# A change to a kernel

A Trainium2 kernel in Tile. Each change is traced through the code before it is run; then its result is given, and at the end why.

## The inputs

From the reference program:

~~~python
D_MODEL = 1024
BATCH = 1
SEQ = 512
DEPTH = 1
N_MEM = 256
XATTN_HEADS = 4
XATTN_HEAD_DIM = D_MODEL // XATTN_HEADS
D_FF = 2816
GLA_HEADS = 4
GLA_DK = 64
GLA_DV = 128
GLA_KEY_W = GLA_HEADS * GLA_DK
GLA_VAL_W = GLA_HEADS * GLA_DV
GATE_RANK = 16
GATE_TAU = 16.0
CHUNK = 64
CONV_W = 512
CONV_K = 3
D_MIX = GLA_VAL_W + CONV_W
EPS = 1e-6
IN_SPLITS = (GLA_KEY_W, GLA_KEY_W, GLA_VAL_W, GLA_VAL_W, GATE_RANK, GATE_RANK,
             CONV_W, CONV_W, CONV_W)
D_IN = sum(IN_SPLITS)
kernel_name = "hybrid_gla_shortconv_macaron_memxattn"
_drawn_inputs = setup_inputs
def setup_inputs(seed: int = 0) -> dict:
    key = jax.random.key(seed)
    ks = iter(jax.random.split(key, 40))
    def dense(shape, fan_in):
        return jax.random.normal(next(ks), shape, jnp.float32) * (fan_in ** -0.5)
    def gain(shape):
        return 1.0 + 0.02 * jax.random.normal(next(ks), shape, jnp.float32)
    def small(shape, scale=0.02, offset=0.0):
        return offset + scale * jax.random.normal(next(ks), shape, jnp.float32)
    L = DEPTH
    return {
        "x": jax.random.normal(next(ks), (BATCH, SEQ, D_MODEL), jnp.float32),
        "mem": jax.random.normal(next(ks), (BATCH, N_MEM, D_MODEL), jnp.float32),
        "ffn1_norm": gain((L, D_MODEL)),
        "ffn1_w_gate": dense((L, D_MODEL, D_FF), D_MODEL),
        "ffn1_w_up": dense((L, D_MODEL, D_FF), D_MODEL),
        "ffn1_w_down": dense((L, D_FF, D_MODEL), D_FF),
        "mix_norm": gain((L, D_MODEL)),
        "w_in": dense((L, D_MODEL, D_IN), D_MODEL),
        "gate_fwd_w": dense((L, GATE_RANK, GLA_KEY_W), GATE_RANK),
        "gate_fwd_b": small((L, GLA_KEY_W), 0.5, 1.0),
        "gate_bwd_w": dense((L, GATE_RANK, GLA_KEY_W), GATE_RANK),
        "gate_bwd_b": small((L, GLA_KEY_W), 0.5, 1.0),
        "gla_norm": gain((L, GLA_VAL_W)),
        "conv_w": dense((L, CONV_K, CONV_W), CONV_K),
        "conv_b": small((L, CONV_W)),
        "w_out": dense((L, D_MIX, D_MODEL), D_MIX),
        "xattn_norm": gain((L, D_MODEL)),
        "mem_norm": gain((L, D_MODEL)),
        "xattn_w_q": dense((L, D_MODEL, D_MODEL), D_MODEL),
        "xattn_w_kv": dense((L, D_MODEL, 2 * D_MODEL), D_MODEL),
        "xattn_w_o": dense((L, D_MODEL, D_MODEL), D_MODEL),
        "ffn2_norm": gain((L, D_MODEL)),
        "ffn2_w_gate": dense((L, D_MODEL, D_FF), D_MODEL),
        "ffn2_w_up": dense((L, D_MODEL, D_FF), D_MODEL),
        "ffn2_w_down": dense((L, D_FF, D_MODEL), D_FF),
        "final_norm": gain((D_MODEL,)),
    }
def setup_inputs(seed=0):
    import zlib
    import numpy as np
    out = dict(_drawn_inputs(seed))
    spreads = {}
    factors = {'ffn1_norm': 4.826,
     'gate_bwd_w': 2.696,
     'gla_norm': 8.0,
     'conv_b': 5.562,
     'xattn_norm': 8.0,
     'mem_norm': 8.0,
     'ffn2_norm': 8.0,
     'final_norm': 2.805}
    for name, (base, spread) in spreads.items():
        noise = np.random.default_rng([zlib.crc32(name.encode()), seed]).standard_normal(out[name].shape)
        drawn = base * np.exp(spread * noise) if base else spread * noise
        out[name] = __import__('jax').numpy.asarray(drawn.astype(out[name].dtype))
    for name, factor in factors.items():
        out[name] = (out[name] * factor).astype(out[name].dtype)
    return out
~~~

## The kernel

This version passes the check below.

~~~python
from contextlib import ExitStack
import concourse.bass as bass
import concourse.tile as tile
from concourse import mybir
from concourse.masks import make_identity
from concourse._compat import with_exitstack
F32 = mybir.dt.float32
F32R = mybir.dt.float32r
I32 = mybir.dt.int32
AF = mybir.ActivationFunctionType
ALU = mybir.AluOpType
AX = mybir.AxisListType
P = 128
T = 512
D = 1024
KD = D // P
DFF = 2816
KF = DFF // P
NM = 256
EPS = 1e-6
H = 4
NCH = 8
WARM = 10
AHEAD = 150
@with_exitstack
def layer_kernel(ctx: ExitStack, tc: tile.TileContext, t: dict, outT: bass.AP):
    nc = tc.nc
    const = ctx.enter_context(tc.tile_pool(name="const", bufs=1))
    resid = ctx.enter_context(tc.tile_pool(name="resid", bufs=1))
    wpool = ctx.enter_context(tc.tile_pool(name="wpool", bufs=2))
    act = ctx.enter_context(tc.tile_pool(name="act", bufs=1))
    tmp = ctx.enter_context(tc.tile_pool(name="tmp", bufs=2))
    small = ctx.enter_context(tc.tile_pool(name="small", bufs=2))
    psum = ctx.enter_context(tc.tile_pool(name="psum", bufs=8, space=bass.MemoryType.PSUM))
    def after(later, earlier):
        tc.add_manual_dep(later.ins, earlier.ins.name,
                          mybir.DependencyInfo(mybir.DependencyClass.NoSync, mybir.DependencyReason.DATA),
                          reason="order of the activation tables")
    def bank(name):
        return psum.tile([P, T], F32, tag="bank", name=name)
    def big(name, dt=F32):
        return act.tile([P, T], dt, tag="big", name=name, bufs=44)
    def unit(src, n, name):
        raw = wpool.tile([P, n], F32, tag="raw", name=f"raw_{name}", bufs=4)
        hi = wpool.tile([P, n], F32R, tag="whi", name=f"whi_{name}", bufs=3)
        lo = wpool.tile([P, n], F32R, tag="wlo", name=f"wlo_{name}", bufs=3)
        if src is not None:
            with tc.high_priority(AHEAD):
                nc.sync.dma_start(raw, src)
                wsplit(raw, hi, lo, slice(0, n))
            return hi, lo
        return raw, hi, lo
    def wsplit(raw, hi, lo, c):
        nc.scalar.activation(hi[:, c], raw[:, c], AF.Copy)
        nc.vector.tensor_tensor(lo[:, c], raw[:, c], hi[:, c].bitcast(F32), ALU.subtract)
    def mm3(ps, whi, wlo, xhi, xlo, start, stop):
        nc.tensor.matmul(ps, lhsT=whi, rhs=xhi, start=start, stop=False)
        nc.tensor.matmul(ps, lhsT=whi, rhs=xlo, start=False, stop=False)
        nc.tensor.matmul(ps, lhsT=wlo, rhs=xhi, start=False, stop=stop)
        tick()
    pend = []
    def tick():
        if pend:
            pend.pop(0)()
    def flush():
        while pend:
            pend.pop(0)()
    def mm_cols(ps, w, x, ks, first=True, last=True, tok=slice(0, T)):
        whi, wlo = w
        for n, (kw, kx) in enumerate(ks):
            c = slice(kw * P, (kw + 1) * P)
            mm3(ps, whi[:, c], wlo[:, c], x[kx][0][:, tok], x[kx][1][:, tok],
                first and n == 0, last and n == len(ks) - 1)
    ALL = [(k, k) for k in range(KD)]
    ones = const.tile([P, P], F32, name="ones")
    nc.gpsimd.memset(ones, 1.0)
    mhalf = const.tile([P, 4], F32, name="mhalf")
    nc.gpsimd.memset(mhalf, -0.5)
    first_table = small.tile([P, 4], F32, tag="warm", name="first_table", bufs=1)
    nc.scalar.activation(first_table, mhalf, AF.Silu)
    wps = bank("warm")
    for i in range(WARM):
        nc.tensor.matmul(wps[:, 0:P], lhsT=ones, rhs=ones, start=(i == 0), stop=(i == WARM - 1))
    onesr = const.tile([P, P], F32R, name="onesr")
    nc.scalar.activation(onesr, ones, AF.Copy)
    ident = const.tile([P, P], F32, name="ident")
    make_identity(nc, ident)
    gains = const.tile([P, 6, KD], F32, name="gains")
    headc = const.tile([P, 2 * H], F32, name="headc")
    convc = const.tile([P, 4, 4], F32, name="convc")
    G1, GMIX, GXA, GMEM, G2, GFIN = range(6)
    x = [resid.tile([P, T], F32, name=f"x{d}") for d in range(KD)]
    xs = [(resid.tile([P, T], F32R, name=f"xh{d}"), resid.tile([P, T], F32R, name=f"xl{d}"))
          for d in range(KD)]
    def split(src, hi, lo):
        nc.scalar.activation(hi, src, AF.Copy)
        nc.vector.tensor_tensor(lo, src, hi.bitcast(F32), ALU.subtract)
    def scaled_split(src, g, hi, lo):
        nc.scalar.activation(hi, src, AF.Copy, scale=g)
        nc.vector.scalar_tensor_tensor(lo, src, g, hi.bitcast(F32), ALU.mult, ALU.subtract)
    def rstd_tok(sq, n, width, name):
        ps = bank(f"rt_{name}")
        r = small.tile([P, n], F32, tag="rt", name=f"r_{name}", bufs=3)
        def one(i, m):
            nc.tensor.matmul(ps[:, i:i + 1], lhsT=sq[m][:, i * P:(i + 1) * P], rhs=ones[:, 0:1],
                             start=(i == 0 and m == 0), stop=(i == n - 1 and m == len(sq) - 1), skip_group_check=True)
        def rest():
            ms = small.tile([P, n], F32, tag="ms", name=f"ms_{name}")
            nc.vector.tensor_scalar(ms, ps[:, 0:n], 1.0 / width, EPS, ALU.mult, ALU.add)
            nc.gpsimd.tensor_tensor(r, ms, mhalf[:, 0:n], ALU.pow)
        todo = [[lambda i=i, m=m: one(i, m) for i in range(n)] for m in range(len(sq))]
        todo[-1].append(rest)
        return r, todo
    def spread(r, n, name, parts=2):
        flush()
        if parts == 1:
            ps = bank(f"sp_{name}")[:, 0:n * P]
            dg = tmp.tile([P, T], F32, tag="sq", name=f"dg_{name}", bufs=2)[:, 0:n * P]
            nc.vector.tensor_tensor(dg.rearrange("p (i c) -> p i c", c=P), ident.unsqueeze(1).broadcast_to([P, n, P]),
                                    r.unsqueeze(2).broadcast_to([P, n, P]), ALU.mult)
            nc.tensor.matmul(ps, lhsT=ones, rhs=dg, start=True, stop=True)
            return ps
        ps = bank(f"sp_{name}")[:, 0:n * P]
        rh = small.tile([P, n], F32R, tag="rh", name=f"rh_{name}")
        rl = small.tile([P, n], F32R, tag="rl", name=f"rl_{name}")
        nc.vector.tensor_copy(rh, r)
        nc.vector.tensor_tensor(rl, r, rh.bitcast(F32), ALU.subtract)
        for m, part in enumerate((rh, rl)):
            dg = tmp.tile([P, T], F32R, tag="sq", name=f"dg_{name}{m}", bufs=2)[:, 0:n * P]
            nc.vector.tensor_tensor(dg.rearrange("p (i c) -> p i c", c=P), ident.unsqueeze(1).broadcast_to([P, n, P]),
                                    part.bitcast(F32).unsqueeze(2).broadcast_to([P, n, P]), ALU.mult)
            nc.tensor.matmul(ps, lhsT=onesr, rhs=dg, start=(m == 0), stop=(m == 1))
        return ps
    class Norm:
        def __init__(self, gi, name):
            self.gi, self.name = gi, name
            self.ssq = tmp.tile([P, T], F32, tag="ssq", name=f"ssq_{name}", bufs=1)
        def scale(self, d):
            if self.gi != GFIN:
                scaled_split(x[d], gains[:, self.gi, d:d + 1], xs[d][0], xs[d][1])
        def square(self, d):
            if d == 0:
                nc.scalar.activation(self.ssq, x[d], AF.Square)
            else:
                sq = tmp.tile([P, T], F32, tag="sq", name=f"sq_{self.name}{d}", bufs=2)
                nc.scalar.activation(sq, x[d], AF.Square)
                nc.gpsimd.tensor_tensor(self.ssq, self.ssq, sq, ALU.add)
        def add(self, d):
            self.scale(d)
            self.square(d)
        def tok(self):
            self.r, todo = rstd_tok([self.ssq], 4, D, self.name)
            pend.extend(todo[0])
            return self.r
        def rows(self):
            ps = spread(self.r, 4, self.name)
            rstd = tmp.tile([P, T], F32, tag="rstd", name=f"rstd_{self.name}", bufs=1)
            nc.scalar.copy(rstd, ps)
            return rstd
    DOWN = ((0, 8), (8, 15), (15, KF))
    def first_units(wgu, norm):
        g, u = unit(None, D, "ga0"), unit(None, D, "ua0")
        for k in range(0, KD, 2):
            c = slice(k * P, (k + 2) * P)
            for d in (k, k + 1):
                nc.sync.dma_start(x[d], t["xT"][d * P:(d + 1) * P, :])
                if d == k:
                    nc.sync.dma_start(g[0][:, c], wgu[0, 0][:, c])
                else:
                    nc.sync.dma_start(u[0][:, c], wgu[0, 1][:, c])
        for k in range(0, KD, 2):
            c = slice(k * P, (k + 2) * P)
            norm.scale(k)
            wsplit(*g, c)
            wsplit(*u, c)
            norm.scale(k + 1)
        return g[1:], u[1:]
    def ffn(wgu, wd, norm, nxt, name, first=None):
        hs = []
        rstd = None
        def finish(f, pg, pu):
            a = tmp.tile([P, T], F32, tag="fa", name=f"fa_{name}{f}")
            nc.vector.tensor_tensor(a, pg, rstd, ALU.mult)
            s = tmp.tile([P, T], F32, tag="fs", name=f"fs_{name}{f}")
            nc.scalar.activation(s, a, AF.Silu)
            b = tmp.tile([P, T], F32, tag="fb", name=f"fb_{name}{f}")
            nc.vector.tensor_tensor(b, pu, rstd, ALU.mult)
            h = tmp.tile([P, T], F32, tag="fh", name=f"fh_{name}{f}")
            nc.gpsimd.tensor_tensor(h, s, b, ALU.mult)
            hh, hl = big(f"hh_{name}{f}", F32R), big(f"hl_{name}{f}", F32R)
            split(h, hh, hl)
            hs.append((hh, hl))
        waiting = []
        wait = 1 if first is None else 2
        for f in range(KF):
            pg, pu = bank(f"pg_{name}{f}"), bank(f"pu_{name}{f}")
            if f == 0 and first is not None:
                g, u = first
                for k in range(KD):
                    mm_cols(pg, g, xs, [(k, k)], k == 0, k == KD - 1)
                    mm_cols(pu, u, xs, [(k, k)], k == 0, k == KD - 1)
                for d in range(KD):
                    norm.square(d)
            else:
                if f == wait:
                    norm.tok()
                mm_cols(pg, unit(wgu[f, 0], D, f"g{name}{f}"), xs, ALL)
                flush()
                mm_cols(pu, unit(wgu[f, 1], D, f"u{name}{f}"), xs, ALL)
                if f == wait:
                    rstd = norm.rows()
            waiting.append((f, pg, pu))
            if rstd is not None:
                for w in waiting:
                    finish(*w)
                waiting = []
        for d in range(KD):
            us = [unit(wd[d, :, k0 * P:k1 * P], (k1 - k0) * P, f"d{name}{d}{k0}") for k0, k1 in DOWN]
            if nxt is None and d == KD - 1:
                finale(us, hs)
                return
            ps = bank(f"pd_{name}{d}")
            for u, (k0, k1) in zip(us, DOWN):
                mm_cols(ps, u, hs, [(k - k0, k) for k in range(k0, k1)], k0 == 0, k1 == KF)
            nc.vector.scalar_tensor_tensor(x[d], ps, 0.5, x[d], ALU.mult, ALU.add)
            (nxt or nf).add(d)
    def finale(us, hs):
        last = KD - 1
        half = T // 2
        toks = [slice(i * half, (i + 1) * half) for i in range(2)]
        sq = [tmp.tile([P, T], F32, tag="sq", name=f"sq_f{i}", bufs=2)[:, 0:half] for i in range(2)]
        parts = [rstd_tok([nf.ssq[:, tok], sq[i]], half // P, D, f"f{i}") for i, tok in enumerate(toks)]
        for i, tok in enumerate(toks):
            y = [tmp.tile([P, T], F32, tag=("fa", "fb", "fs", "fh")[d], name=f"y{d}_{i}") for d in range(KD // 2)]
            def gain(d, tok=tok, y=y):
                nc.scalar.activation(y[d // 2][:, (d % 2) * half:(d % 2 + 1) * half], x[d][:, tok], AF.Copy,
                                     scale=gains[:, GFIN, d:d + 1])
            def out(i=i, tok=tok, y=y):
                ps = spread(parts[i][0], half // P, f"f{i}", 1)
                for d in range(KD // 2):
                    nc.vector.tensor_tensor(y[d].rearrange("p (e c) -> p e c", c=half),
                                            y[d].rearrange("p (e c) -> p e c", c=half),
                                            ps.unsqueeze(1).broadcast_to([P, 2, half]), ALU.mult)
                    nc.sync.dma_start(outT[2 * d * P:2 * (d + 1) * P, tok].rearrange("(e p) c -> p e c", p=P),
                                      y[d].rearrange("p (e c) -> p e c", c=half))
            for d in range(last):
                gain(d)
            ps = bank(f"pd_f{i}")[:, 0:half]
            if i == 0:
                pend.extend([lambda: None] * 10 + parts[0][1][0] + parts[1][1][0])
            for u, (k0, k1) in zip(us, DOWN):
                mm_cols(ps, u, hs, [(k - k0, k) for k in range(k0, k1)], k0 == 0, k1 == KF, tok)
            nc.vector.scalar_tensor_tensor(x[last][:, tok], ps, 0.5, x[last][:, tok], ALU.mult, ALU.add)
            nc.vector.tensor_tensor(sq[i], x[last][:, tok], x[last][:, tok], ALU.mult)
            gain(last)
            if i == 0:
                pend.extend([lambda: None] * 3 + parts[0][1][1] + [lambda: None] * 7 + [out])
            else:
                flush()
                for f in parts[1][1][1]:
                    f()
                out()
    nc.scalar.dma_start(gains, t["gains"])
    n1 = Norm(G1, "n1")
    first = first_units(t["w1gu"], n1)
    nmix = Norm(GMIX, "nmix")
    ffn(t["w1gu"], t["w1d"], n1, nmix, "a", first)
    win = t["win"]
    NP = H // 2
    DIRS = range(2)
    nc.sync.dma_start(headc, t["headc"])
    nc.sync.dma_start(convc, t["convc"])
    gbias = const.tile([P, 2 * NP], F32, name="gbias")
    for r in DIRS:
        for hh in range(2):
            nc.sync.dma_start(gbias[hh * 64:(hh + 1) * 64, r * NP:(r + 1) * NP],
                              t["headc"][r * 64:(r + 1) * 64, hh:H:2])
    gatew = big("gatew")[0:32, :]
    for r in DIRS:
        nc.sync.dma_start(gatew[:, r * NP * P:(r + 1) * NP * P].rearrange("p (h c) -> p h c", c=64),
                          t["gatew"].rearrange("p (h r c) -> p r h c", r=2, c=64)[:, r])
    gh, gl = big("gh", F32R)[0:32, :], big("gl", F32R)[0:32, :]
    split(gatew, gh, gl)
    mraw = [big(f"mraw{i}") for i in range(KD // 2)]
    for i in range(KD // 2):
        nc.sync.dma_start(mraw[i], t["memT"][i])
    mf = const.tile([P, P], F32, name="mf")
    mb = const.tile([P, P], F32, name="mb")
    nc.gpsimd.memset(mf, 1.0)
    nc.gpsimd.memset(mb, 1.0)
    nc.gpsimd.affine_select(mf, mf, pattern=[[1, P]], compare_op=ALU.is_ge, fill=0.0, base=0, channel_multiplier=-1)
    nc.gpsimd.affine_select(mb, mb, pattern=[[-1, P]], compare_op=ALU.is_ge, fill=0.0, base=0, channel_multiplier=1)
    nc.gpsimd.memset(mf[0:64, 64:128], 0.0)
    nc.gpsimd.memset(mb[64:128, 0:64], 0.0)
    rst = [big(f"rst{r}") for r in DIRS]
    for r, first_of in enumerate((0, 63)):
        nc.gpsimd.memset(rst[r], 1.0)
        nc.gpsimd.memset(rst[r][:, first_of:T:64], 0.0)
    VK = {0: (256, 4), 1: (288, 3)}
    vps = {}
    def vz(part, at=None, then=None):
        width, per = VK[part]
        for i in range(4):
            if part == 0:
                if i % 2 == 0:
                    vb = bank(f"vps0{i}")
                vps[0, i] = vb[:, (i % 2) * width:(i % 2 + 1) * width]
            else:
                vps[1, i] = bank(f"vps1{i}")[:, 0:width]
        for j, src in enumerate(win[f"v{part}"]):
            n = min(per, KD - j * per)
            whi, wlo = unit(src[:, 0:n * width], n * width, f"wv{part}{j}")
            for kk in range(n):
                k = j * per + kk
                if k == at:
                    then()
                c = slice(kk * width, (kk + 1) * width)
                for i in range(4):
                    tk = slice(i * P, (i + 1) * P)
                    st = k == 0 and (part == 1 or i % 2 == 0)
                    for m, (xv, wv) in enumerate(((0, whi), (0, wlo), (1, whi))):
                        nc.tensor.matmul(vps[part, i], lhsT=xs[k][xv][:, tk], rhs=wv[:, c], start=st and m == 0,
                                         stop=(k == KD - 1 and m == 2), skip_group_check=True)
                    tick()
    vz(1, 4, nmix.tok)
    rtok = nmix.r
    v = [big(f"v{i}") for i in range(4)]
    zn = small.tile([P, 4, 32], F32, tag="zn", name="zn", bufs=1)
    flush()
    for i in range(4):
        nc.vector.tensor_scalar_mul(zn[:, i, :], vps[1, i][:, 256:288], rtok[:, i:i + 1])
    rstd = nmix.rows()
    for i in range(4):
        nc.vector.tensor_scalar_mul(v[i][:, 256:512], vps[1, i][:, 0:256], rtok[:, i:i + 1])
    q2 = [big(f"q2_{j}") for j in range(NP)]
    k2 = [big(f"k2_{j}") for j in range(NP)]
    def qk(dst, key, j, sc, between=None):
        ps = bank(f"{key}ps{j}")
        w = unit(win[key][j], D, f"w{key}{j}")
        mm_cols(ps, w, xs, ALL[:4], True, False)
        if between:
            between()
        mm_cols(ps, w, xs, ALL[4:], False, True)
        nc.vector.scalar_tensor_tensor(dst[j], ps, sc, rstd, ALU.mult, ALU.mult)
    zh = tmp.tile([32, T], F32R, tag="fa", name="zh")
    zl = tmp.tile([32, T], F32R, tag="fa", name="zl")
    def turn_z():
        zps = bank("zps")
        for i in range(4):
            nc.tensor.transpose(zps[0:32, i * P:(i + 1) * P], zn[:, i, :], ident)
        nc.scalar.copy(zh, zps[0:32, :])
        nc.vector.tensor_tensor(zl, zps[0:32, :], zh.bitcast(F32), ALU.subtract)
    GT = [(r, j) for j in range(NP) for r in DIRS]
    lgs, ts, lns = {}, {}, []
    def gates():
        for r, j in GT:
            ps = bank(f"gps{r}{j}")
            n = r * NP + j
            c = slice(n * P, (n + 1) * P)
            mm3(ps, gh[:, c], gl[:, c], zh, zl, True, True)
            ta = big(f"ta{r}{j}")
            nc.scalar.activation(ta, ps, AF.Abs, bias=gbias[:, n:n + 1])
            mn = big(f"mn{r}{j}")
            nc.vector.tensor_scalar(mn, ps, gbias[:, n:n + 1], 0.0, ALU.add, ALU.min)
            lgs[r, j] = mn
            ts[r, j] = ta
        exps = [nc.scalar.activation(ts[g], ts[g], AF.Exp, scale=-1.0) for g in GT]
        lns.extend(nc.scalar.activation(ts[g], ts[g], AF.Ln, bias=1.0) for g in GT)
        for ln in lns:
            for e in exps:
                after(ln, e)
        for g in GT:
            nc.vector.tensor_tensor(lgs[g], lgs[g], ts[g], ALU.subtract)
    qk(q2, "q", 0, 0.125, turn_z)
    qk(q2, "q", 1, 0.125, gates)
    qin, kin, kst, dec = {}, {}, {}, {}
    def gate(r, j):
        bc, lg = ts[r, j], lgs[r, j]
        if r == 0:
            nc.vector.tensor_tensor_scan(bc, rst[0], lg, 0.0, ALU.mult, ALU.add)
        else:
            nc.vector.tensor_tensor_scan(bc[:, ::-1], rst[1][:, ::-1], lg[:, ::-1], 0.0, ALU.mult, ALU.add)
        last_of = 63 if r == 0 else 0
        blh = small.tile([P, NCH], F32, tag="bl", name=f"bl{r}{j}", bufs=4)
        nc.vector.tensor_copy(blh, bc[:, last_of:T:64])
        nc.vector.tensor_tensor(lg.rearrange("p (n c) -> p n c", c=64), blh.unsqueeze(2).broadcast_to([P, NCH, 64]),
                                bc.rearrange("p (n c) -> p n c", c=64), ALU.subtract)
        dh = small.tile([P, NCH], F32, tag="dec", name=f"dec{r}{j}", bufs=4)
        e1 = big(f"e1{r}{j}")
        e = nc.scalar.activation(e1, bc, AF.Exp, scale=1.0 / 16.0)
        for ln in lns:
            after(e, ln)
        nc.scalar.activation(lg, lg, AF.Exp, scale=1.0 / 16.0)
        nc.scalar.activation(bc, bc, AF.Exp, scale=-1.0 / 16.0)
        nc.scalar.activation(dh, blh, AF.Exp, scale=1.0 / 16.0)
        dec[r, j] = dh
        nc.vector.tensor_tensor(lg, k2[j], lg, ALU.mult)
        kst[r, j] = lg
        nc.gpsimd.tensor_tensor(bc, k2[j], bc, ALU.mult)
        kin[r, j] = bc
        nc.gpsimd.tensor_tensor(e1, q2[j], e1, ALU.mult)
        qin[r, j] = e1
    qk(k2, "k", 0, 1.0)
    qk(k2, "k", 1, 1.0)
    gate(0, 0)
    vz(0)
    for i in range(4):
        nc.vector.tensor_scalar_mul(v[i][:, 0:256], vps[0, i], rtok[:, i:i + 1])
    gate(1, 0)
    ROWS = [slice(0, 64), slice(64, 128)]
    sr = []
    mixed = [None] * KD
    def gla(j):
        Ss = {}
        def S(r, rows, n):
            return Ss[r][n // 4][rows, (n % 4) * P:(n % 4 + 1) * P]
        for r in DIRS:
            tp = bank(f"tp{r}{j}")
            for i in range(4):
                nc.tensor.transpose(tp[:, i * P:(i + 1) * P], kst[r, j][:, i * P:(i + 1) * P], ident)
            kn = big(f"kn{r}{j}")
            nc.scalar.copy(kn, tp)
            Ss[r] = [big(f"S{r}{j}{i}") for i in range(2)]
            order = list(range(NCH)) if r == 0 else list(range(NCH))[::-1]
            nc.gpsimd.memset(S(r, slice(0, P), order[0]), 0.0)
            yield
            dS = [bank(f"dS{r}{j}{i}") for i in range(2)]
            for n in order:
                tk = ROWS[n % 2]
                for hh in range(2):
                    h = 2 * j + hh
                    nc.tensor.matmul(dS[n % 2][ROWS[hh], (n // 2) * P:(n // 2 + 1) * P],
                                     lhsT=kn[tk, (n // 2) * P + hh * 64:(n // 2) * P + (hh + 1) * 64],
                                     rhs=v[n // 2][tk, h * P:(h + 1) * P],
                                     start=n in order[:2], stop=n in order[-2:], skip_group_check=True)
            def ds(n):
                return dS[n % 2][:, (n // 2) * P:(n // 2 + 1) * P]
            full = slice(0, P)
            nc.vector.tensor_copy(S(r, full, order[1]), ds(order[0]))
            for a, b in zip(order[1:], order[2:]):
                nc.vector.scalar_tensor_tensor(S(r, full, b), S(r, full, a), dec[r, j][:, a:a + 1], ds(a),
                                               ALU.mult, ALU.add)
            yield
        aps = [[bank(f"ap{j}{hh}{r}") for r in DIRS] for hh in range(2)]
        for i in range(4):
            c = slice(i * P, (i + 1) * P)
            for r in DIRS:
                for hh in range(2):
                    nc.tensor.matmul(aps[hh][r][:, c], lhsT=kin[r, j][ROWS[hh], c], rhs=qin[r, j][ROWS[hh], c],
                                     start=(i == 0), stop=(i == 3), skip_group_check=True)
        atts = []
        for hh in range(2):
            att = big(f"att{j}{hh}")
            nc.gpsimd.memset(att, 0.0)
            def put(mask, src):
                nc.vector.copy_predicated(att.rearrange("p (i c) -> p i c", c=P),
                                          mask.bitcast(I32).unsqueeze(1).broadcast_to([P, 4, P]),
                                          src.rearrange("p (i c) -> p i c", c=P))
            put(mb, aps[hh][1])
            both = big(f"both{j}{hh}")
            nc.vector.tensor_tensor(both, aps[hh][0], att, ALU.add)
            put(mf, both)
            atts.append(att)
        yield
        ops = [bank(f"ops{j}{hh}") for hh in range(2)]
        for hh in range(2):
            h = 2 * j + hh
            for i in range(4):
                c = slice(i * P, (i + 1) * P)
                nc.tensor.matmul(ops[hh][:, c], lhsT=v[i][:, h * P:(h + 1) * P], rhs=atts[hh][:, c],
                                 start=(i == 0), stop=False, skip_group_check=True)
        for n in range(NCH):
            c = slice(n * 64, (n + 1) * 64)
            for r in DIRS:
                for hh in range(2):
                    nc.tensor.matmul(ops[hh][:, c], lhsT=S(r, ROWS[hh], n), rhs=qin[r, j][ROWS[hh], c],
                                     start=False, stop=(n == NCH - 1 and r == 1), skip_group_check=True)
        os, sqs = [], []
        for hh in range(2):
            sq = big(f"osq{j}{hh}")
            nc.scalar.activation(sq, ops[hh], AF.Square)
            o = big(f"o{j}{hh}")
            nc.vector.tensor_copy(o, ops[hh])
            os.append(o)
            sqs.append(sq)
        yield
        rs = []
        for hh in range(2):
            r_, todo = rstd_tok([sqs[hh]], 4, P, f"o{j}{hh}")
            pend.extend(todo[0])
            rs.append(r_)
        yield
        for hh in range(2):
            nc.gpsimd.tensor_tensor(os[hh], os[hh], sr[2 * j + hh], ALU.mult)
        for hh in range(2):
            h = 2 * j + hh
            ps = spread(rs[hh], 4, f"o{h}")
            nc.vector.scalar_tensor_tensor(os[hh], os[hh], headc[:, H + h:H + h + 1], ps, ALU.mult, ALU.mult)
            ah, al = big(f"ah{h}", F32R), big(f"al{h}", F32R)
            split(os[hh], ah, al)
            mixed[h] = (ah, al)
            yield
    rstd2 = big("rstd2")
    nc.vector.tensor_tensor(rstd2, rstd, rstd, ALU.mult)
    def conv(j):
        cps = bank(f"cps{j}")
        mm_cols(cps, unit(win["c"][j], D, f"wc{j}"), xs, ALL)
        cs = tmp.tile([P, T], F32, tag="fa", name=f"cs{j}")
        nc.vector.tensor_tensor(cs, cps, rstd2, ALU.mult)
        yield
        xps = bank(f"xps{j}")
        mm_cols(xps, unit(win["x"][j], D, f"wx{j}"), xs, ALL)
        u = tmp.tile([P, T], F32, tag="fh", name=f"u{j}")
        nc.vector.tensor_tensor(u, xps, cs, ALU.mult)
        cv = tmp.tile([P, T], F32, tag="fb", name=f"cv{j}")
        nc.scalar.activation(cv, u, AF.Identity, scale=convc[:, j, 1:2], bias=convc[:, j, 3:4])
        nc.vector.scalar_tensor_tensor(cv[:, 1:T], u[:, 0:T - 1], convc[:, j, 0:1], cv[:, 1:T], ALU.mult, ALU.add)
        nc.vector.scalar_tensor_tensor(cv[:, 0:T - 1], u[:, 1:T], convc[:, j, 2:3], cv[:, 0:T - 1], ALU.mult, ALU.add)
        nc.gpsimd.tensor_tensor(cv, cv, rstd, ALU.mult)
        yield
        bps = bank(f"bps{j}")
        mm_cols(bps, unit(win["b"][j], D, f"wb{j}"), xs, ALL)
        bs = tmp.tile([P, T], F32, tag="fs", name=f"bs{j}")
        nc.vector.tensor_tensor(bs, bps, cv, ALU.mult)
        ch, cl = big(f"ch{j}", F32R), big(f"cl{j}", F32R)
        split(bs, ch, cl)
        mixed[4 + j] = (ch, cl)
        yield
    mem = {}
    def mem_squares():
        mssq = big("mssq")
        nc.scalar.activation(mssq, mraw[0], AF.Square)
        for i in range(1, KD // 2):
            sq = tmp.tile([P, T], F32, tag="sq", name=f"msq{i}", bufs=2)
            nc.scalar.activation(sq, mraw[i], AF.Square)
            nc.vector.tensor_tensor(mssq, mssq, sq, ALU.add)
        r_, todo = rstd_tok([mssq[:, 0:NM], mssq[:, NM:2 * NM]], 2, D, "mem")
        for part in todo:
            pend.extend(part)
        mem["r"] = r_
    def mem_rows():
        mem["rows"] = big("mr")[:, 0:NM]
        nc.scalar.copy(mem["rows"], spread(mem["r"], 2, "mem"))
    ms = []
    def mem_split(d):
        raw = mraw[d // 2][:, (d % 2) * NM:(d % 2 + 1) * NM]
        f = tmp.tile([P, T], F32, tag="fa", name=f"mf{d}")[:, 0:NM]
        nc.vector.scalar_tensor_tensor(f, raw, gains[:, GMEM, d:d + 1], mem["rows"], ALU.mult, ALU.mult)
        m2 = big(f"mem{d}", F32R)
        split(f, m2[:, 0:NM], m2[:, NM:2 * NM])
        ms.append(m2)
    def evict_split(ps, hi, lo):
        nc.scalar.activation(hi, ps, AF.Copy)
        nc.vector.tensor_tensor(lo, ps, hi.bitcast(F32), ALU.subtract)
    mk = []
    def mem_keys():
        for n in range(KD):
            ps = bank(f"mkps{n}")
            whi, wlo = unit(t["wk"][n], D, f"wk{n}")
            for k in range(KD):
                c = slice(k * P, (k + 1) * P)
                mm3(ps[:, 0:NM], whi[:, c], wlo[:, c], ms[k][:, 0:NM], ms[k][:, NM:2 * NM], k == 0, k == KD - 1)
            m2 = big(f"mk{n}", F32R)
            evict_split(ps[:, 0:NM], m2[:, 0:NM], m2[:, NM:2 * NM])
            mk.append(m2)
            yield
    mv = []
    def mem_values():
        mvp = [[bank(f"mvp{i}{c}") for c in range(2)] for i in range(2)]
        for k in range(KD):
            whi, wlo = unit(t["wv"][k], D, f"wmv{k}")
            for i in range(2):
                for c in range(2):
                    cs = slice(c * T, (c + 1) * T)
                    mh, ml = ms[k][:, i * P:(i + 1) * P], ms[k][:, NM + i * P:NM + (i + 1) * P]
                    nc.tensor.matmul(mvp[i][c], lhsT=mh, rhs=whi[:, cs], start=(k == 0), stop=False)
                    nc.tensor.matmul(mvp[i][c], lhsT=mh, rhs=wlo[:, cs], start=False, stop=False)
                    nc.tensor.matmul(mvp[i][c], lhsT=ml, rhs=whi[:, cs], start=False, stop=(k == KD - 1))
                    tick()
            if k < KD - 1:
                yield
        for i in range(2):
            row = []
            for c in range(2):
                vh, vl = big(f"mvh{i}{c}", F32R), big(f"mvl{i}{c}", F32R)
                evict_split(mvp[i][c], vh, vl)
                row.append((vh, vl))
            mv.append(row)
        yield
    def silu_r():
        for h in range(H):
            rps = bank(f"rps{h}")
            mm_cols(rps, unit(win["r"][h], D, f"wr{h}"), xs, ALL)
            a = tmp.tile([P, T], F32, tag="fa", name=f"ra{h}")
            nc.vector.tensor_tensor(a, rps, rstd, ALU.mult)
            s = big(f"rs{h}")
            nc.scalar.activation(s, a, AF.Silu)
            sr.append(s)
            yield
    def chain(gens):
        for g in gens:
            yield from g
    g0, g1 = gla(0), gla(1)
    cv = chain(conv(j) for j in range(4))
    rr, kk = silu_r(), mem_keys()
    next(cv)
    next(g0)
    next(cv)
    next(g0)
    gate(0, 1)
    next(g0)
    next(cv)
    next(g0)
    gate(1, 1)
    next(cv)
    next(g0)
    mem_squares()
    next(cv)
    next(g0)
    mem_rows()
    next(cv)
    for h in range(H):
        next(rr)
        if h == 0:
            next(g1)
        if h == 1:
            next(g1)
            next(g1)
        if h == 2:
            next(g1)
        mem_split(2 * h)
        mem_split(2 * h + 1)
    next(g0)
    next(kk)
    next(g1)
    next(kk)
    next(g0)
    next(g0)
    next(kk)
    next(g1)
    next(cv)
    next(g1)
    next(cv)
    next(cv)
    next(g1)
    next(g1)
    for _ in cv:
        pass
    for _ in kk:
        pass
    for _ in mem_values():
        pass
    def project(w, src, order, nxt, name):
        for d in range(KD):
            ps = bank(f"pp_{name}{d}")
            mm_cols(ps, unit(w[d], D, f"{name}{d}"), src, order)
            nc.vector.tensor_tensor(x[d], ps, x[d], ALU.add)
            nxt.add(d)
    nxa = Norm(GXA, "nxa")
    project(t["wout"], mixed, [(i, (i + 4) % KD) for i in range(KD)], nxa, "wo")
    sc = small.tile([P, 4], F32, tag="sc", name="sc", bufs=1)
    qx = []
    def queries(n):
        ps = bank(f"qxps{n}")
        mm_cols(ps, unit(t["wq"][n], D, f"wq{n}"), xs, ALL)
        qh, ql = big(f"qxh{n}", F32R), big(f"qxl{n}", F32R)
        nc.scalar.activation(qh, ps, AF.Copy)
        nc.vector.tensor_tensor(ql, ps, qh.bitcast(F32), ALU.subtract)
        qx.append((qh, ql))
    p_t = {}
    def scores(h):
        pe2 = [big(f"pe{h}{i}") for i in range(2)]
        p_t[h] = [pe2[i // 2][:, (i % 2) * NM:(i % 2 + 1) * NM] for i in range(4)]
        for i in range(4):
            sp = bank(f"sp{h}{i}")
            tk = slice(i * P, (i + 1) * P)
            for j in range(2):
                n = 2 * h + j
                kh, kl = mk[n][:, 0:NM], mk[n][:, NM:2 * NM]
                nc.tensor.matmul(sp[:, 0:NM], lhsT=qx[n][0][:, tk], rhs=kh, start=(j == 0), stop=False)
                nc.tensor.matmul(sp[:, 0:NM], lhsT=qx[n][0][:, tk], rhs=kl, start=False, stop=False)
                nc.tensor.matmul(sp[:, 0:NM], lhsT=qx[n][1][:, tk], rhs=kh, start=False, stop=(j == 1))
            pe = p_t[h][i]
            mx = small.tile([P, 1], F32, tag="mx", name=f"mx{h}{i}", bufs=4)
            nc.vector.reduce_max(mx, sp[:, 0:NM], AX.X)
            nb = small.tile([P, 1], F32, tag="nb", name=f"nb{h}{i}", bufs=4)
            nc.vector.scalar_tensor_tensor(nb, mx, -1.0, sc[:, i:i + 1], ALU.mult, ALU.mult)
            sm = small.tile([P, 1], F32, tag="sm", name=f"sm{h}{i}", bufs=4)
            nc.scalar.activation(pe, sp[:, 0:NM], AF.Exp, scale=sc[:, i:i + 1], bias=nb, accum_out=sm)
            ri = small.tile([P, 1], F32, tag="ri", name=f"ri{h}{i}", bufs=4)
            nc.vector.reciprocal(ri, sm)
            nc.vector.tensor_scalar_mul(pe, pe, ri)
    pts = {}
    def turn(h):
        pts[h] = []
        for m in range(2):
            tp = bank(f"xtp{h}{m}")
            for i in range(4):
                nc.tensor.transpose(tp[:, i * P:(i + 1) * P], p_t[h][i][:, m * P:(m + 1) * P], ident)
            ph, pl = big(f"pth{h}{m}", F32R), big(f"ptl{h}{m}", F32R)
            nc.scalar.activation(ph, tp, AF.Copy)
            nc.vector.tensor_tensor(pl, tp, ph.bitcast(F32), ALU.subtract)
            pts[h].append((ph, pl))
    xo = []
    def values(h):
        for j in range(2):
            n = 2 * h + j
            op = bank(f"xop{n}")
            for m in range(2):
                cs = slice((n % 4) * P, (n % 4 + 1) * P)
                vh, vl = mv[m][n // 4]
                mm3(op, vh[:, cs], vl[:, cs], pts[h][m][0], pts[h][m][1], m == 0, m == 1)
            oh, ol = big(f"xoh{n}", F32R), big(f"xol{n}", F32R)
            nc.scalar.activation(oh, op, AF.Copy)
            nc.vector.tensor_tensor(ol, op, oh.bitcast(F32), ALU.subtract)
            xo.append((oh, ol))
    queries(0)
    rx = nxa.tok()
    queries(1)
    nc.vector.tensor_scalar_mul(sc, rx, 1.0 / 16.0)
    for h in range(1, H):
        queries(2 * h)
        scores(h - 1)
        queries(2 * h + 1)
        turn(h - 1)
        if h > 1:
            values(h - 2)
    scores(H - 1)
    values(H - 2)
    n2 = Norm(G2, "n2")
    early = 2
    wo = []
    for d in range(early):
        wo.append((bank(f"pp_wx{d}"), unit(t["wxo"][d], D, f"wx{d}")))
        mm_cols(wo[d][0], wo[d][1], xo, ALL[:6], True, False)
    turn(H - 1)
    wo.append((bank(f"pp_wx{early}"), unit(t["wxo"][early], D, f"wx{early}")))
    mm_cols(wo[early][0], wo[early][1], xo, ALL[:6], True, False)
    values(H - 1)
    for d in range(KD):
        if d < len(wo):
            ps = wo[d][0]
            mm_cols(ps, wo[d][1], xo, ALL[6:], False, True)
        else:
            ps = bank(f"pp_wx{d}")
            mm_cols(ps, unit(t["wxo"][d], D, f"wx{d}"), xo, ALL)
        nc.vector.tensor_tensor(x[d], ps, x[d], ALU.add)
        n2.add(d)
    nf = Norm(GFIN, "nf")
    ffn(t["w2gu"], t["w2d"], n2, None, "b")
def _cols(w):
    k, n = w.shape
    return w.reshape(k // P, P, n // P, P).transpose(2, 1, 0, 3).reshape(n // P, P, k)
def _rows(w, g):
    k, n = w.shape
    return w.reshape(k // (P * g), g, P, n).transpose(0, 2, 1, 3).reshape(k // (P * g), P, g * n)
def _layout(i):
    import numpy as np
    a = {}
    a["xT"] = i["x"][0].T
    a["memT"] = i["mem"][0].T.reshape(KD // 2, 2, P, NM).transpose(0, 2, 1, 3).reshape(KD // 2, P, 2 * NM)
    g = [i["ffn1_norm"][0], i["mix_norm"][0], i["xattn_norm"][0], i["mem_norm"][0], i["ffn2_norm"][0], i["final_norm"]]
    a["gains"] = np.stack(g).reshape(6, KD, P).transpose(2, 0, 1)
    for n, f in (("1", "ffn1"), ("2", "ffn2")):
        a[f"w{n}gu"] = np.stack([_cols(i[f"{f}_w_gate"][0]), _cols(i[f"{f}_w_up"][0])], axis=1)
        a[f"w{n}d"] = _cols(i[f"{f}_w_down"][0])
    w = i["w_in"][0]
    a["win_q"], a["win_k"] = _cols(w[:, 0:256]), _cols(w[:, 256:512])
    a["win_r"] = _cols(w[:, 1024:1536])
    a["win_v0"] = _rows(w[:, 512:768], 4)
    vz = np.zeros((D + P, 288), w.dtype)
    vz[:D] = w[:, np.r_[768:1024, 1536:1568]]
    a["win_v1"] = _rows(vz, 3)
    a["win_b"], a["win_c"], a["win_x"] = (_cols(w[:, s:s + 512]) for s in (1568, 2080, 2592))
    gw = np.zeros((32, H, 2, 64), w.dtype)
    gw[0:16, :, 0, :] = i["gate_fwd_w"][0].reshape(16, H, 64)
    gw[16:32, :, 1, :] = i["gate_bwd_w"][0].reshape(16, H, 64)
    a["gatew"] = gw.reshape(32, H * P)
    gb = np.concatenate([i["gate_fwd_b"][0].reshape(H, 64), i["gate_bwd_b"][0].reshape(H, 64)], axis=1)
    a["headc"] = np.concatenate([gb.T, i["gla_norm"][0].reshape(H, P).T], axis=1)
    cv = np.concatenate([i["conv_w"][0], i["conv_b"]], axis=0)
    a["convc"] = cv.reshape(4, 4, P).transpose(2, 1, 0)
    a["wout"] = _cols(i["w_out"][0][np.r_[512:1024, 0:512]])
    a["wq"], a["wxo"] = _cols(i["xattn_w_q"][0]), _cols(i["xattn_w_o"][0])
    a["wk"], a["wv"] = _cols(i["xattn_w_kv"][0][:, :D]), _rows(i["xattn_w_kv"][0][:, D:], 1)
    return {k: np.ascontiguousarray(v) for k, v in a.items()}
def kernel(**inputs):
    import numpy as np
    import concourse.bacc as bacc
    from concourse.bass_utils import run_bass_kernel_spmd
    arrays = _layout({k: np.asarray(v) for k, v in inputs.items()})
    nc = bacc.Bacc("TRN2", target_bir_lowering=False, num_devices=1)
    aps = {n: nc.dram_tensor(f"in_{n}", a.shape, mybir.dt.from_np(a.dtype), kind="ExternalInput").ap()
           for n, a in arrays.items()}
    aps["win"] = {n[4:]: aps[n] for n in arrays if n.startswith("win_")}
    out = nc.dram_tensor("out_T", (D, T), F32, kind="ExternalOutput").ap()
    with tile.TileContext(nc) as tc:
        layer_kernel(tc, aps, out)
    r = run_bass_kernel_spmd(nc, [{f"in_{n}": a for n, a in arrays.items()}], core_ids=[0])
    return np.ascontiguousarray(r.results[0]["out_T"].T)[None]
~~~

## The check

Each version is built for the chip and then run in the instruction-level simulator with its race detector on. The run must end, and the outputs must be finite and agree with the reference within bounds. A version can fail by a data race, a semaphore race, a deadlock, NaN or inf, wrong values, a read of memory that it has not written, or a refusal by the build. The simulator fills memory that was never written with NaN and refuses most reads of bytes that still belong to an earlier tile. Tile gives a tile its slot at its first write; tiles of one tag take their slots in the order in which the code first writes them, while other ready work may be reordered; a deadlock over slots is found when the kernel is built.

## Change 1, to the kernel above

~~~diff
--- before.py
+++ after.py
@@ -74,8 +74,9 @@
     ALL = [(k, k) for k in range(KD)]
     ones = const.tile([P, P], F32, name="ones")
     nc.gpsimd.memset(ones, 1.0)
-    mhalf = const.tile([P, 4], F32, name="mhalf")
-    nc.gpsimd.memset(mhalf, -0.5)
+    mhalf8 = const.tile([P, 8], F32, name="mhalf")
+    nc.gpsimd.memset(mhalf8, -0.5)
+    mhalf = mhalf8[:, 0:4]
     first_table = small.tile([P, 4], F32, tag="warm", name="first_table", bufs=1)
     nc.scalar.activation(first_table, mhalf, AF.Silu)
     wps = bank("warm")
@@ -290,8 +291,11 @@
     nc.gpsimd.memset(mb, 1.0)
     nc.gpsimd.affine_select(mf, mf, pattern=[[1, P]], compare_op=ALU.is_ge, fill=0.0, base=0, channel_multiplier=-1)
     nc.gpsimd.affine_select(mb, mb, pattern=[[-1, P]], compare_op=ALU.is_ge, fill=0.0, base=0, channel_multiplier=1)
-    nc.gpsimd.memset(mf[0:64, 64:128], 0.0)
-    nc.gpsimd.memset(mb[64:128, 0:64], 0.0)
+    mdiag = const.tile([P, 2, 64], F32, name="mdiag")
+    for r, mask in enumerate((mf, mb)):
+        for p in range(2):
+            blk = slice(p * 64, (p + 1) * 64)
+            nc.vector.tensor_copy(mdiag[blk, r, :], mask[blk, blk])
     rst = [big(f"rst{r}") for r in DIRS]
     for r, first_of in enumerate((0, 63)):
         nc.gpsimd.memset(rst[r], 1.0)
@@ -441,34 +445,39 @@
                 nc.vector.scalar_tensor_tensor(S(r, full, b), S(r, full, a), dec[r, j][:, a:a + 1], ds(a),
                                                ALU.mult, ALU.add)
             yield
-        aps = [[bank(f"ap{j}{hh}{r}") for r in DIRS] for hh in range(2)]
-        for i in range(4):
-            c = slice(i * P, (i + 1) * P)
-            for r in DIRS:
-                for hh in range(2):
-                    nc.tensor.matmul(aps[hh][r][:, c], lhsT=kin[r, j][ROWS[hh], c], rhs=qin[r, j][ROWS[hh], c],
-                                     start=(i == 0), stop=(i == 3), skip_group_check=True)
-        atts = []
+        aps = [bank(f"ap{j}{hh}") for hh in range(2)]
+        both = []
         for hh in range(2):
-            att = big(f"att{j}{hh}")
-            nc.gpsimd.memset(att, 0.0)
-            def put(mask, src):
-                nc.vector.copy_predicated(att.rearrange("p (i c) -> p i c", c=P),
-                                          mask.bitcast(I32).unsqueeze(1).broadcast_to([P, 4, P]),
-                                          src.rearrange("p (i c) -> p i c", c=P))
-            put(mb, aps[hh][1])
-            both = big(f"both{j}{hh}")
-            nc.vector.tensor_tensor(both, aps[hh][0], att, ALU.add)
-            put(mf, both)
-            atts.append(att)
+            bt = big(f"both{j}{hh}")
+            nc.gpsimd.memset(bt, 0.0)
+            both.append(bt)
+        HALF = T // 2
+        for r in DIRS:
+            for i in range(4):
+                for p in range(2):
+                    c = slice(i * P + p * 64, i * P + (p + 1) * 64)
+                    for hh in range(2):
+                        nc.tensor.matmul(aps[hh][ROWS[p], r * HALF + i * 64:r * HALF + (i + 1) * 64],
+                                         lhsT=kin[r, j][ROWS[hh], c], rhs=qin[r, j][ROWS[hh], c],
+                                         start=(r == 0 and i == 0), stop=(r == 1 and i == 3), skip_group_check=True)
+        att = big(f"att{j}")
+        for hh in range(2):
+            nc.vector.copy_predicated(both[hh].rearrange("p (r i c) -> p r i c", r=2, c=64),
+                                      mdiag.bitcast(I32).unsqueeze(2).broadcast_to([P, 2, 4, 64]),
+                                      aps[hh].rearrange("p (r i c) -> p r i c", r=2, c=64))
+            nc.vector.tensor_tensor(att[:, hh * HALF:(hh + 1) * HALF], both[hh][:, 0:HALF], both[hh][:, HALF:T],
+                                    ALU.add)
         yield
         ops = [bank(f"ops{j}{hh}") for hh in range(2)]
-        for hh in range(2):
-            h = 2 * j + hh
+        for turn_ in range(2):
             for i in range(4):
-                c = slice(i * P, (i + 1) * P)
-                nc.tensor.matmul(ops[hh][:, c], lhsT=v[i][:, h * P:(h + 1) * P], rhs=atts[hh][:, c],
-                                 start=(i == 0), stop=False, skip_group_check=True)
+                for hh in range(2):
+                    p = hh if turn_ == 0 else 1 - hh
+                    h = 2 * j + hh
+                    nc.tensor.matmul(ops[hh][:, i * P + p * 64:i * P + (p + 1) * 64],
+                                     lhsT=v[i][ROWS[p], h * P:(h + 1) * P],
+                                     rhs=att[ROWS[p], hh * HALF + i * 64:hh * HALF + (i + 1) * 64],
+                                     start=(i == 0 and turn_ == 0), stop=False, skip_group_check=True)
         for n in range(NCH):
             c = slice(n * 64, (n + 1) * 64)
             for r in DIRS:
@@ -480,26 +489,47 @@
             sq = big(f"osq{j}{hh}")
             nc.scalar.activation(sq, ops[hh], AF.Square)
             o = big(f"o{j}{hh}")
-            nc.vector.tensor_copy(o, ops[hh])
+            nc.vector.tensor_tensor(o, ops[hh], sr[2 * j + hh], ALU.mult)
             os.append(o)
             sqs.append(sq)
         yield
-        rs = []
+        rps = bank(f"rt_o{j}")
+        r8 = small.tile([P, 8], F32, tag="rt", name=f"r_o{j}", bufs=3)
+        def sums(hh, i):
+            nc.tensor.matmul(rps[:, hh * 4 + i:hh * 4 + i + 1], lhsT=sqs[hh][:, i * P:(i + 1) * P],
+                             rhs=ones[:, 0:1], start=(hh == 0 and i == 0), stop=(hh == 1 and i == 3),
+                             skip_group_check=True)
+        def roots():
+            ms = small.tile([P, 8], F32, tag="ms", name=f"ms_o{j}")
+            nc.vector.tensor_scalar(ms, rps[:, 0:8], 1.0 / P, EPS, ALU.mult, ALU.add)
+            nc.gpsimd.tensor_tensor(r8, ms, mhalf8, ALU.pow)
+        pend.extend([lambda hh=hh, i=i: sums(hh, i) for hh in range(2) for i in range(4)] + [roots])
+        yield
+        flush()
+        rh = small.tile([P, 8], F32R, tag="rh", name=f"rh_o{j}")
+        rl = small.tile([P, 8], F32R, tag="rl", name=f"rl_o{j}")
+        nc.vector.tensor_copy(rh, r8)
+        nc.vector.tensor_tensor(rl, r8, rh.bitcast(F32), ALU.subtract)
+        dgs = []
         for hh in range(2):
-            r_, todo = rstd_tok([sqs[hh]], 4, P, f"o{j}{hh}")
-            pend.extend(todo[0])
-            rs.append(r_)
+            for m, part in enumerate((rh, rl)):
+                dg = big(f"dg_o{j}{hh}{m}", F32R)
+                nc.vector.tensor_tensor(dg.rearrange("p (i c) -> p i c", c=P),
+                                        ident.unsqueeze(1).broadcast_to([P, 4, P]),
+                                        part[:, hh * 4:hh * 4 + 4].bitcast(F32).unsqueeze(2).broadcast_to([P, 4, P]),
+                                        ALU.mult)
+                dgs.append(dg)
         yield
         for hh in range(2):
-            nc.gpsimd.tensor_tensor(os[hh], os[hh], sr[2 * j + hh], ALU.mult)
-        for hh in range(2):
             h = 2 * j + hh
-            ps = spread(rs[hh], 4, f"o{h}")
+            ps = bank(f"sp_o{h}")
+            for m in range(2):
+                nc.tensor.matmul(ps, lhsT=onesr, rhs=dgs[2 * hh + m], start=(m == 0), stop=(m == 1))
             nc.vector.scalar_tensor_tensor(os[hh], os[hh], headc[:, H + h:H + h + 1], ps, ALU.mult, ALU.mult)
             ah, al = big(f"ah{h}", F32R), big(f"al{h}", F32R)
             split(os[hh], ah, al)
             mixed[h] = (ah, al)
-            yield
+        yield
     rstd2 = big("rstd2")
     nc.vector.tensor_tensor(rstd2, rstd, rstd, ALU.mult)
     def conv(j):
@@ -612,37 +642,42 @@
     next(cv)
     next(g0)
     gate(1, 1)
-    next(cv)
+    next(rr)
     next(g0)
+    next(rr)
     mem_squares()
     next(cv)
     next(g0)
+    next(cv)
     mem_rows()
+    next(g0)
+    next(g1)
     next(cv)
-    for h in range(H):
-        next(rr)
-        if h == 0:
-            next(g1)
-        if h == 1:
-            next(g1)
-            next(g1)
-        if h == 2:
-            next(g1)
-        mem_split(2 * h)
-        mem_split(2 * h + 1)
+    mem_split(0)
+    mem_split(1)
     next(g0)
-    next(kk)
     next(g1)
-    next(kk)
+    next(rr)
+    mem_split(2)
+    mem_split(3)
     next(g0)
-    next(g0)
-    next(kk)
+    next(g1)
+    next(g1)
+    next(rr)
+    mem_split(4)
+    mem_split(5)
     next(g1)
     next(cv)
     next(g1)
     next(cv)
-    next(cv)
+    mem_split(6)
+    mem_split(7)
     next(g1)
+    for _ in range(3):
+        next(kk)
+    next(g1)
+    next(kk)
+    next(kk)
     next(g1)
     for _ in cv:
         pass
~~~

### Trace

1. Hunks in order.
- H1: `mhalf8` is [P,8]; `mhalf` is its view 0:4.
- H2: the off-diagonal memsets of `mf`, `mb` go; `mdiag` [P,2,64] in `const` is filled by four VectorE copies.
- H3: `aps` shrinks to two banks of tag "bank" with 64×64 matmuls; `both` is memset; `copy_predicated` uses 4-D views; one `att` tile.
- H4: the `ops` matmuls become K=64, N=64, alternating `ROWS[p]`.
- H5: `o = ops * sr`; `rps`, `r8`, `rh`, `rl`, `dgs`, `sp_o`; tags rt, ms, rh, rl, big; one yield moves.
- H6: new order of the generators.

2. H1, H2. The memset covers all 8 columns. The copies write `mdiag[0:64,r,:]` and `mdiag[64:128,r,:]` for r=0,1, so every byte is written. `mf` keeps col−p ≥ 0; `mask[blk, blk]` at p=64+a, col=64+b keeps b ≥ a, the same triangle. `mf` and `mb` have no other reader now, so the dropped memsets cost nothing.

3. H3 flags. For r=0,i=0 the matmuls with p=0 (partitions 0–63) and p=1 (64–127) both have start=True. The Trainium skill, PSUM — Partial Sum Buffer, says a start clears bits only over the bank and the quadrants written, and that a later matmul overwrites where the bit is clear. p=1 does not disturb p=0. Columns r*256+i*64: (0,0)→0:64, (0,3)→192:256, (1,3)→448:512, each written once per partition half. Bank hh always gets operands from `ROWS[hh]`, one row tile. The bank is fully and correctly written.

4. H3 values. `copy_predicated` views: out [P,2,4,64], mask `mdiag` broadcast over i with index r matching, data from PSUM. Three free dims; both SBUF operands start at partition 0; one PSUM input. `both` holds zeros elsewhere from its memset. `att[:, hh*256...]` = forward + backward. The old code gave forward+backward on the diagonal, forward above, backward below: identical. Both halves of `att` are written before the yield.

5. H4 values. Output columns i*128+p*64 are the queries of chunk 2i+p; lhsT `v[i][ROWS[p]]` are its keys; rhs `att[ROWS[p], hh*256+i*64...]` matches step 3. Start at turn 0, i=0 occurs once per bank on 128 partitions. Turn 0 fills one half of each 128 block, turn 1 the other; the state matmuls then add onto set bits. Arithmetic agrees.

6. H4 row tiles. Are two row tiles sent into one bank? Issue order:
- turn 0, i=3: ops0 from rows 0–63; ops1 from rows 64–127.
- turn 1, i=0: ops0 from rows 64–127; ops1 from rows 0–63.
- turn 1, i=3: ops0 from rows 64–127; ops1 from rows 0–63.
- state n=0, r=0: ops0 from `S(r, ROWS[0])`, rows 0–63; ops1 rows 64–127.
Each output is `ops[hh][:, ...]`, all four quadrants. At the first boundary ops0 is written from row tile 0, then one matmul intervenes on row tile 64 into ops1, then ops0 from row tile 64. The same skill page says different row tiles may not use one bank at the same time, that software must synchronise them, and that such writes into one bank × quadrant raise the collision error. Tile gives two TensorE instructions queue order only; no line in H4 adds a wait.

7. Does the interleave close it? The two ops0 writes are A (tile 0), then B (tile 64, ops1), then C (tile 64, ops0). The Trainium skill, TensorE: Matmul & The Clock Gate, says matmuls start and end in program order, and that those on different row groups overlap, starting a few ns apart. C shares its row group with B and needs its own weights, whose load overlaps running matmuls when the row group differs or the background buffer is used. So C streams behind B, and A started before B with the same 64 columns. That makes a real overlap of A and C unlikely, but the drain of one matmul overlaps the fill of the next, and no semaphore separates A from C. For ops1: B, then C (tile 64, ops0), then D (tile 0, ops1). D shares a row group with A only, so it can start a few ns after C; C itself follows B's streaming, which leaves B draining while D fills. The `turn_` layout places one same-tile matmul between each conflicting pair at both boundaries. Whether one such matmul counts as ordering, the Trainium skill does not say. The old code had K=128 matmuls followed by `ROWS[hh]` only, never two 64-row tiles in one bank, and `dS` uses one bank per row tile. The suspicion stays open as a possible bank conflict.

8. H6 yield counts. gla yields 9 times: two per direction, att, o, sums, dgs, end. g0 calls: four before `gate(1,1)`, then the 5th (att), 6th (ops, o), 7th, 8th, 9th. g1 calls: 1, 2, 3, 4, 5, 6, 7, 8, 9. cv: 4 early by count? Before `gate(1,1)` three calls; later five; the loop drains the rest of 12. rr has four calls, kk five of eight.

9. Lists before use. g0's 6th step reads `sr[0]`, `sr[1]` after two `next(rr)`; g1's 6th reads `sr[2]`, `sr[3]` after the fourth. `gate(1,1)` precedes g1's third step. `mem_split(7)` precedes the first `next(kk)`. The todo of `mem_squares` is run by the ticks of the `next(cv)` after it, before `mem_rows`, which also calls `flush()` first.

10. H5. `sums` writes columns 0–7 of `rps`, start once, columns disjoint. `flush()` runs `roots` before `rh` reads `r8`. `rps` takes its slot at first write and is released by `roots`. Tag rt, bufs=3: `rtok` was last read before `gate(1,0)`; mem r is released in `mem_rows`. rh/rl, bufs=2, are each read at once. `o = ops*sr` reads PSUM on VectorE, beside the ScalarE Square on the same bank, as Tile serialises. The product order is unchanged.

11. Tag big, 44 slots. At g0 step 5: mraw 4, v 4, rstd2 1, conv0 2, q2[1] freed after gate; pair 0 kin/qin 4 plus S 4; pair 1 12 at most; sr 2; both 2, att 1: about 36. At g1 step 5: mraw 1, ms 6, mr 1, v 4, rstd2 1, conv0–1 4, g0 mixed 4, sr 2, kin/qin 4, S 4, both/att 3: 34. At g0 step 8: mraw 4, mr, v 4, rstd2, conv 4, os 2, dgs 4, pair 1 about 10, ms 2: near 33. At g1 step 8: ms 8, mk 3, mixed 8, rstd2, os 2, dgs 4: 26. All below 44. Growth is about 0.5 KiB per partition; the total is not formed.

12. Weighing. Values, coverage, slot counts and generator order close. The riskiest new access is the write of `ops[hh]` from both row tiles; `p = hh if turn_ == 0 else 1 - hh` only puts one matmul between the pair and adds no wait. The documented rule names exactly this case as unsafe under Tile, so the bank conflict at the turn boundary in gla(0) is forecast as the first failure, with a pass the close alternative.

Verdict before the run: it fails with a data race (chance of passing: 44 in 100).

### Result

The version failed with a data race.

~~~text
PsumBankConflict: PSUM bank conflict (core 0): PE WRITE(ops00_3459) and the earlier PE WRITE(ops00_3459) both use PSUM bank 2, partitions 0-31, and nothing orders them: the earlier instruction is PE instruction #2137 and engine PE is only synchronized with PE instructions through #2102. PSUM collision: two Tensor Engine matmuls from different row tiles (stationary operands at SBUF partitions 0 and 64, tiling mode 64x128) write the same PSUM bank quadrant (partitions 0-127 and 0-127) without ordering. The PE array runs different row tiles of one tiling mode concurrently; on trn2 this is NRT error 1004 (PSUM_COLLISION) at 4 or more fp32 columns per matmul and silently wrong sums at 1-2 columns.
Prior Instruction I-3467 :  PE Matmult out=[dt.float32@ops00_3459_set+384:[[512, 128], [1, 64]]] in=[dt.float32@att0_3366_set+192:[[512, 64], [1, 64]], dt.float32@v3_2739_set:[[512, 64], [1, 128]]] start_tensor_calc=False stop_tensor_calc=False tile_size=(64, 128) tile_position=(0, 0) 
Current Instruction I-3469 :  PE Matmult out=[dt.float32@ops00_3459_set+64:[[512, 128], [1, 64]]] in=[dt.float32@att0_3366_set+32768:[[512, 64], [1, 64]], dt.float32@v0_2736_set+32768:[[512, 64], [1, 128]]] start_tensor_calc=False stop_tensor_calc=False tile_size=(64, 128) tile_position=(64, 0) 
~~~

## Trying a fix

Steps 6 and 7 of the trace found this. The prior write, `ops00` column 384 from `v3`, is turn 0, i=3 on row tile 0. The current one, column 64 at +32768, is turn 1, i=0 on row tile 64. Synchronization reaches only #2102, before #2137. Each row tile needs its own bank.

~~~diff
--- before.py
+++ after.py
@@ -470,4 +470,5 @@
         yield
         ops = [bank(f"ops{j}{hh}") for hh in range(2)]
+        cross = [bank(f"cross{j}{hh}") for hh in range(2)]
         for turn_ in range(2):
             for i in range(4):
@@ -475,8 +476,12 @@
                     p = hh if turn_ == 0 else 1 - hh
                     h = 2 * j + hh
-                    nc.tensor.matmul(ops[hh][:, i * P + p * 64:i * P + (p + 1) * 64],
+                    if turn_ == 0:
+                        dst = ops[hh][:, i * P + p * 64:i * P + (p + 1) * 64]
+                    else:
+                        dst = cross[hh][:, i * 64:(i + 1) * 64]
+                    nc.tensor.matmul(dst,
                                      lhsT=v[i][ROWS[p], h * P:(h + 1) * P],
                                      rhs=att[ROWS[p], hh * HALF + i * 64:hh * HALF + (i + 1) * 64],
-                                     start=(i == 0 and turn_ == 0), stop=False, skip_group_check=True)
+                                     start=(i == 0), stop=(i == 3 and turn_ == 1), skip_group_check=True)
         for n in range(NCH):
             c = slice(n * 64, (n + 1) * 64)
@@ -485,4 +490,10 @@
                     nc.tensor.matmul(ops[hh][:, c], lhsT=S(r, ROWS[hh], n), rhs=qin[r, j][ROWS[hh], c],
                                      start=False, stop=(n == NCH - 1 and r == 1), skip_group_check=True)
+        oc = big(f"oc{j}")
+        for hh in range(2):
+            part = oc[:, hh * HALF:(hh + 1) * HALF]
+            nc.scalar.copy(part, cross[hh][:, 0:HALF])
+            own = ops[hh].rearrange("p (i q c) -> p q i c", q=2, c=64)[:, 1 - hh]
+            nc.vector.tensor_tensor(own, own, part.rearrange("p (i c) -> p i c", c=64), ALU.add)
         os, sqs = [], []
         for hh in range(2):
~~~

Each `ops[hh]` now sees only `ROWS[hh]`, and each `cross[hh]` only `ROWS[1 - hh]`. State matmuls overwrite the opposite-parity columns first, because their bits are clear, then add; VectorE joins the parts with one PSUM input. Four banks of eight are used here, and `oc` brings the big count to about 37 of 44. The remaining risks are the strided in-place PSUM write and a later fault in the new normalization, both smaller than the chance of closure. Chance of passing: 87 in 100.

The patched version passed the check.

The pass confirms that separate banks per row tile remove the conflict; the patched version was not run on a chip. The patch cures the fault: the 64-row matmuls stay, and `ops[hh]` and `cross[hh]` each take one row tile. It gives up accumulating the opposite-parity columns wholly in one bank: a ScalarE copy and a VectorE add now precede the Square. The turn from `att` to state matmuls is covered too. The try says that each row tile needs its own bank; the rule asks only that writes of different row tiles be kept from running at once, and a semaphore wait between them would also meet it.

## Why change 1 failed

The deciding rule comes from the message and from the Trainium skill, PSUM — Partial Sum Buffer, which agree: different row tiles must not share a bank at once, and software must synchronise them. Queue order between two TensorE writes does not. In the original kernel, bank hh took 128-row matmuls and then only `ROWS[hh]`. By the skill page, real overlap at 64 columns gives error 1004 on a chip. Whether this pair overlaps there: not run.

The trace in hindsight. Step 6 decided it, with the first boundary that it lists. Step 7 left open whether one intervening matmul orders the pair; the checker does not accept it.

Two details of step 11 are false. At g0 step 5 one `sr` tile has been written in program order, not two, since only one `next(rr)` comes before that step. At g0 step 8 three `mraw` tiles are live, not four, since `mem_split(0)` and `mem_split(1)` have already used up `mraw[0]`. And `conv` holds no bank across a yield, since it evicts `cps`, `xps` and `bps` before each one. Neither of these slips touches the verdict. The tag totals of step 11 were estimates; the patched version adds one tile of tag big, `oc`, per pair of heads and still built.

To carry over. When a change splits a matmul into operand slices of 64 or 32 rows, list for each PSUM bank and 32-partition quadrant which row tile every matmul comes from. Where one quadrant of a bank sees two row tiles of one tiling mode, look for a wait or an explicit drain between them; interleaving other matmuls is not one.
